# A change to a kernel

A Trainium2 kernel in Tile for eight cores. Each change is traced through the code before it is run; then its result is given, and at the end why.

## The inputs

From the reference program:

~~~python
D_MODEL = 1024
BATCH = 1
SEQ = 1024
DEPTH = 1
GRID_W = 64
CTX_LEN = 256
NA_HEADS = 8
NA_DH = 64
NA_W = NA_HEADS * NA_DH
NA_KH = 8
NA_KW = 16
GDN_HEADS = 4
GDN_DK = 128
GDN_DV = 128
GDN_W = GDN_HEADS * GDN_DV
GDN_QKV_W = 2 * GDN_HEADS * GDN_DK + GDN_W
GDN_CHUNK = 64
CONV_K = 5
ROPE_AXIS_DIM = GDN_DK // 2
ROPE_BASE = 10000.0
EPS = 1e-6
MIX_W = NA_W + GDN_W
IN_WIDTHS = (NA_W, NA_W, NA_W, NA_W, GDN_QKV_W, GDN_W, 2 * GDN_HEADS, 2 * GDN_HEADS)
IN_DIM = sum(IN_WIDTHS)
IN_SPLITS = tuple(int(s) for s in np.cumsum(IN_WIDTHS)[:-1])
kernel_name = 'hybrid_natten_gdn_diffusion_block'
_drawn_inputs = setup_float32
def setup_float32(seed: int = 0) -> dict:
    key = jax.random.key(0)
    ks = jax.random.split(key, 16)
    f32 = jnp.float32
    nrm = lambda kk, shape, s: jax.random.normal(kk, shape, f32) * s
    x = nrm(ks[0], (BATCH, SEQ, D_MODEL), 1.0)
    c = nrm(ks[1], (BATCH, D_MODEL), 1.0)
    ctx = nrm(ks[2], (BATCH, CTX_LEN, D_MODEL), 1.0)
    c_ctx = nrm(ks[3], (D_MODEL,), 1.0)
    w_ada = nrm(ks[4], (DEPTH, D_MODEL, 3 * D_MODEL), 0.5 * D_MODEL ** -0.5)
    b_ada = nrm(ks[5], (DEPTH, 3 * D_MODEL), 0.01)
    g_pre = 1.0 + nrm(ks[6], (DEPTH, D_MODEL), 0.02)
    g_post = 1.0 + nrm(ks[7], (DEPTH, D_MODEL), 0.02)
    w_in = nrm(ks[8], (DEPTH, D_MODEL, IN_DIM), D_MODEL ** -0.5)
    conv_w = nrm(ks[9], (DEPTH, CONV_K, GDN_QKV_W), CONV_K ** -0.5)
    rpb = nrm(ks[10], (DEPTH, NA_HEADS, 2 * NA_KH - 1, 2 * NA_KW - 1), 0.1)
    A_log = jnp.log(jax.random.uniform(ks[11], (DEPTH, 2, GDN_HEADS), f32, 1.0, 16.0))
    dt = jnp.exp(jax.random.uniform(ks[12], (DEPTH, 2, GDN_HEADS), f32,
                                    math.log(1e-3), math.log(1e-1)))
    dt_bias = dt + jnp.log(-jnp.expm1(-dt))
    gdn_norm_w = 1.0 + nrm(ks[13], (DEPTH, GDN_DV), 0.02)
    w_out = nrm(ks[14], (DEPTH, MIX_W, D_MODEL), MIX_W ** -0.5)
    return {'x': x, 'c': c, 'ctx': ctx, 'c_ctx': c_ctx, 'w_ada': w_ada, 'b_ada': b_ada,
            'g_pre': g_pre, 'g_post': g_post, 'w_in': w_in, 'conv_w': conv_w, 'rpb': rpb,
            'A_log': A_log, 'dt_bias': dt_bias, 'gdn_norm_w': gdn_norm_w, 'w_out': w_out}
def setup_float32(seed=0):
    import zlib
    import numpy as np
    out = dict(_drawn_inputs(seed))
    spreads = {}
    factors = {'b_ada': 4.821, 'g_pre': 6.551, 'g_post': 8.0, 'rpb': 8.0, 'gdn_norm_w': 8.0}
    for name, (base, spread) in spreads.items():
        noise = np.random.default_rng([zlib.crc32(name.encode()), seed]).standard_normal(out[name].shape)
        drawn = base * np.exp(spread * noise) if base else spread * noise
        out[name] = jnp.asarray(drawn.astype(out[name].dtype))
    for name, factor in factors.items():
        out[name] = (out[name] * factor).astype(out[name].dtype)
    return out
def setup_inputs():
    return {k: jnp.asarray(v).astype(jnp.bfloat16) for k, v in setup_float32(0).items()}
~~~

## The kernel

This version passes the check below. Parts that the changes do not touch are left out, as marked.

~~~python
import numpy as np
import ml_dtypes
from concourse import mybir
import concourse.bass as bass
from concourse.libnrt import get_dma_mask_from_physical, logical_to_physical_core_id
from concourse.kernels.custom_comms.mesh import (
    tile_mesh_allgather_device,
    tile_mesh_alltoall_device,
)
AF = mybir.ActivationFunctionType
ALU = mybir.AluOpType
AX = mybir.AxisListType
BF = mybir.dt.bfloat16
HF = mybir.dt.float16
F32 = mybir.dt.float32
NEG = -1.0e30
G8 = [list(range(8))]
KSET = [(0, 4), (0, 4), (0, 5), (1, 6), (2, 7), (3, 8), (4, 8), (4, 8)]
LEVELS = [1, 2, 4, 8, 16, 32, 64]
def input_shard_spec():
    a8 = ("core_a", "core_b", "hbm")
    return {"w_ada": (None, None, a8), "x": (None, a8, None), "ctx": (None, a8, None)}
def _bf(a):
    return np.ascontiguousarray(np.asarray(a, np.float32).astype(ml_dtypes.bfloat16))
def _hf(a):
    return np.ascontiguousarray(np.asarray(a, np.float32).astype(np.float16))
def _mkap(ap, dims):
    from concourse.ap import AP
    return AP(tensor=ap.tensor, offset=ap.offset, ap=dims)
def _peers(arm):
    base = arm.logical - arm.logical % 8
    def to(r):
        ph = logical_to_physical_core_id(base + r, arm.node_id_4)
        return ph % 8, get_dma_mask_from_physical(int(arm) % 128, ph)
    return arm.logical % 8, to
def _arrivals(arm):
    base = arm.logical - arm.logical % 8
    me = int(arm) % 128
    return sum(bin(get_dma_mask_from_physical(logical_to_physical_core_id(base + q, arm.node_id_4), me)).count("1") for q in range(8))
def _tables():
# ... lines 41 to 53 left out
    C = np.concatenate([np.cos(ar), np.cos(ar), np.cos(ac), np.cos(ac)], 1)
    S = np.concatenate([-np.sin(ar), np.sin(ar), -np.sin(ac), np.sin(ac)], 1)
# ... lines 56 to 61 left out
    tri = (j[:, None] <= j[None, :]).astype(np.float32)
    t["tri"] = tri
    sel = np.zeros((10, 10, 128), np.float32)
    for n in range(10):
        sel[n, n] = 16.0
# ... lines 67 to 87 left out
def kernel(tc, ins, outs):
    nc = tc.nc
    out = outs[0]
    T = _tables()
    D = {k: nc.inline_tensor(v, name="tb_" + k) for k, v in T.items()}
    sy = nc.sync
    from contextlib import ExitStack
    with ExitStack() as es:
# ... lines 96 to 98 left out
        dp = es.enter_context(tc.tile_pool(name="dp", bufs=1, space=bass.MemoryType.DRAM))
        tmp = es.enter_context(tc.sbuf_pool(name="tmp", bufs=1))
        def bank(dt=F32, name="b"):
            return ps.tile([128, 512 if dt == F32 else 1024], dt, name=name, tag="b")
        def t_(shape, dt=HF, name=None, tag=None):
            return sb.tile(shape, dt, name=name, tag=tag or name)
        aq = nc.scalar
        cb = t_([128, 384], BF, name="cb")
        sy.dma_start(out=cb[:], in_=D["cb"][:, :])
        identb, revb, negm = cb[:, 0:128], cb[:, 128:256], cb[:, 256:384]
# ... lines 109 to 115 left out
        sy.dma_start(out=wada[:], in_=ins["w_ada"][0].rearrange("(k p) n -> p k n", p=128))
        xt = t_([128, 1024], BF, name="xt")
        sy.dma_start(out=xt[:], in_=ins["x"][0])
        ct = t_([32, 1024], BF, name="ct")
        sy.dma_start(out=ct[:], in_=ins["ctx"][0])
        ch = t_([128, 704], name="ch")
        ident, rev = ch[:, 0:128], ch[:, 128:256]
        lmask = ch[:, 256:704].rearrange("p (l c) -> p l c", l=7)
        sy.dma_start(out=ch[:], in_=D["ch"][:, :])
        pid = sy.partition_id()
        dr = sy.snap(pid % 2)
        hd = sy.snap(pid // 2)
        pid_v = nc.vector.partition_id()
        dr_v = nc.vector.snap(pid_v % 2)
# ... lines 130 to 134 left out
        bcol = nc.vector.snap(dr_v * 4 + pid_v // 2)
        wv = ins["w_in"][0].rearrange("(k p) n -> p k n", p=128)
        wg = t_([128, 8, 3, 128], BF, name="wg")
        cwr = t_([15, 128], BF, name="cwr")
        gpr = t_([8, 128], BF, name="gpr")
        alog = t_([128, 2], BF, name="alog")
        def ldg(s):
            sy.dma_start(out=wg[:, :, s, :], in_=wv[:, :, bass.ds(hd * 128 + (2048 + 512 * s), 128)])
        sy.dma_start(out=alog[:, 0:1], in_=ins["A_log"][0].rearrange("d h -> (d h)")[bass.ds(dr * 4 + hd, 1)].partition_broadcast(128))
        sy.dma_start(out=alog[:, 1:2], in_=ins["dt_bias"][0].rearrange("d h -> (d h)")[bass.ds(dr * 4 + hd, 1)].partition_broadcast(128))
        ldg(1)
        for s in range(3):
            sy.dma_start(out=cwr[s * 5:(s + 1) * 5, :], in_=ins["conv_w"][0, :, bass.ds(hd * 128 + 512 * s, 128)])
        sy.dma_start(out=gpr[:], in_=ins["g_post"][0].rearrange("(k p) -> k p", p=128))
        ldg(0)
        ldg(2)
        perm = t_([128, 128], name="perm")
        sy.dma_start(out=perm[:], in_=D["perm"][bass.ds(dr, 1)].rearrange("o p n -> (o p) n"))
        dirf = t_([128, 130], F32, name="dirf")
        sy.dma_start(out=dirf[:], in_=D["dirf"][bass.ds(dr, 1)].rearrange("o p n -> (o p) n"))
        permf = dirf[:, 0:128]
# ... lines 156 to 163 left out
        ones_b = t_([128, 128], name="ones_b")
# ... lines 165 to 168 left out
        scr = dp.tile([1, 640], BF, name="scr")
        Brev = t_([128, 14, 64], BF, name="Brev")
        sel = t_([10, 1280], name="sel")
        nmask = t_([128, 12, 128], BF, name="nmask")
        def warm(n, rhs):
            wm = bank(F32, "wm")
            w = rhs.shape[-1]
            for _ in range(n):
                last = nc.tensor.matmul(wm[:, 0:w], identb, rhs, start=True, stop=True)
            return last
# ... lines 179 to 183 left out
        def pt_(shape, name, dt=F32):
            return sb.tile(shape, dt, name=name)
# ... lines 186 to 207 left out
        junk = tmp.tile([128, 1024], BF, name="junk", tag="junk", bufs=2)
        junk2 = tmp.tile([128, 1024], BF, name="junkb", tag="junk", bufs=2)
        nc.scalar.activation(out=junk[:, 0:512], in_=xt[:, 0:512], func=AF.Square, accum_out=ss[:, 0:1])
        nc.vector.scalar_tensor_tensor(out=junk2[:, 0:512], in0=xt[:, 512:1024], scalar=1.0, in1=xt[:, 512:1024],
                                       op0=ALU.mult, op1=ALU.mult, accum_out=ss[:, 1:2])
        cwp = bank(F32, "cwp")
        nc.tensor.matmul(cwp[:, 0:15], cwr[:], identb[0:15, 0:15], start=True, stop=True)
        gpp = bank(BF, "gpp")
        nc.tensor.transpose(gpp[:, 0:8], gpr[:], identb[0:8, 0:8])
        rsx = t_([128, 1], F32, name="rsx")
        rsc = t_([32, 1], F32, name="rsc")
        nc.scalar.activation(out=junk[0:32, 512:1024], in_=ct[:, 0:512], func=AF.Square, accum_out=ss[0:32, 2:3])
        nc.vector.scalar_tensor_tensor(out=junk2[0:32, 512:1024], in0=ct[:, 512:1024], scalar=1.0, in1=ct[:, 512:1024],
                                       op0=ALU.mult, op1=ALU.mult, accum_out=ss[0:32, 3:4])
# ... lines 222 to 229 left out
        pX = [ps2.tile([128, 1024], F32, name=f"pX{i}", tag="na") for i in range(2)]
        pC = bank(F32, "pC")
        def px_(k):
            return pX[k // 2 % 2][:, (k // 4 * 2 + k % 2) * 128:(k // 4 * 2 + k % 2) * 128 + 128]
# ... lines 234 to 238 left out
        madd = t_([128, 24, 2], F32, name="madd")
# ... lines 240 to 258 left out
        with tc.collective(replica_groups=G8, sems=5, stream="hT", shared_outs=[h[:] for h in hT] + [hTc[:]]) as cc:
# ... lines 260 to 267 left out
                cc.wait_inc(cc.sems[h], incs[h], acquire=[hT[h][:]])
            cc.wait_inc(cc.sems[4], incs[4], acquire=[hTc[:]])
        wqk = t_([128, 8, 128], BF, name="wqk")
        wtm = t_([128, 8, 208], BF, name="wtm")
        ropet = t_([128, 1024], name="ropet")
        tri = t_([128, 128], F32, name="tri")
        gnw = t_([128, 128], BF, name="gnw")
        wout = t_([128, 8, 1024], BF, name="wout")
        with tc.issue_after(trig.ins):
            for w_ in (wqk, wtm, ropet, tri, gnw, wout, nmask, sel):
                nc.gpsimd.memset(w_[(slice(0, 1),) + (slice(None),) + (slice(0, 1),) * (len(w_.shape) - 2)], 0.0)
            nc.gpsimd.dma_start(out=scr[:, :], in_=zpad[:])
        sy.dma_start(out=wtm[:, :, 0:64], in_=wv[:, :, bass.ds(pid * 64 + 1024, 64)])
        sy.dma_start(out=wtm[:, :, 80:144], in_=wv[:, :, bass.ds(pid * 64 + 1536, 64)])
        sy.dma_start(out=wtm[:, :, 144:208], in_=wv[:, :, bass.ds(pid * 64 + 3584, 64)])
        sy.dma_start(out=wtm[:, :, 64:80], in_=wv[:, :, 4096:4112])
        rope = ropet[:].rearrange("p (t a c) -> p t a c", t=2, a=4)
        sy.dma_start(out=ropet[:], in_=D["rope"][bass.ds(dr, 1)].rearrange("o p n -> (o p) n"))
        sy.dma_start(out=wqk[:, :, 0:64], in_=wv[:, :, bass.ds(pid * 64, 64)])
        sy.dma_start(out=wqk[:, :, 64:128], in_=wv[:, :, bass.ds(pid * 64 + 512, 64)])
        sy.dma_start(out=tri[:], in_=D["tri"][:, :])
        sy.dma_start(out=gnw[:], in_=ins["gdn_norm_w"][0].partition_broadcast(128))
        sy.dma_start(out=scr[0, 48:48 + 465], in_=ins["rpb"][0, bass.ds(pid, 1)].rearrange("o a b -> o (a b)"))
        sy.dma_start(out=sel[:], in_=D["sel"][:, :])
        sy.dma_start(out=nmask[:], in_=D["nmask"][:, :, :])
        for a2 in range(2):
            off = 48 + (-6 - (1 - a2) + 7) * 31 + (0 - 63 + 15)
            src = _mkap(scr[0, off:off + 1], [[1, 64], [31, 14], [1, 64]])
            sy.dma_start(out=Brev[a2 * 64:(a2 + 1) * 64, :, :], in_=src)
        sy.dma_start(out=wout[:], in_=ins["w_out"][0].rearrange("(k p) n -> p k n", p=128))
        wd = t_([128, 15, 128], name="wd")
        es2 = ExitStack()
        es2.enter_context(tc.issue_after(hsd.ins))
        cw = t_([128, 15], F32, name="cw")
        nc.vector.tensor_copy(out=cw[:], in_=cwp[:, 0:15])
        for a in (5, 6, 7, 8, 9, 0, 1, 2, 3, 4, 10, 11, 12, 13, 14):
            nc.vector.tensor_scalar(out=wd[:, a, :], in0=ident, scalar1=cw[:, a:a + 1], scalar2=None, op0=ALU.mult)
        al = pt_([128, 2], "al")
        nc.vector.tensor_copy(out=al[:], in_=alog[:])
        ggc = pt_([128, 8], "ggc")
        nc.vector.tensor_tensor(out=ggc[:], in0=gpp[:, 0:8], in1=madd[:, 16:24, 0], op=ALU.mult)
        gdg = t_([128, 8, 128], name="gdg")
        for k in range(8):
            nc.vector.tensor_scalar(out=gdg[:, k, :], in0=ident[:], scalar1=ggc[:, k:k + 1], scalar2=None, op0=ALU.mult)
        grow = t_([128, 1024], F32, name="grow")
        for h in range(2):
            pg = bank(F32, "pg")
            nc.tensor.matmul(pg[:, :], ones_b[:], gdg[:, 4 * h:4 * h + 4, :].rearrange("p a b -> p (a b)"), start=True, stop=True)
            nc.vector.tensor_copy(out=grow[:, h * 512:(h + 1) * 512], in_=pg[:, :])
        es2.close()
        eA = pt_([128, 1], "eA")
        nc.scalar.activation(out=eA[:], in_=al[:, 0:1], func=AF.Exp)
        sil = pt_([128, 1], "sil")
        nc.scalar.activation(out=sil[:], in_=eA[:], func=AF.Silu)
        Xm = [t_([128, 7, 5, 128], name=f"Xm{g}") for g in range(2)]
        Dm = [t_([128, 5, 128], name=f"Dm{g}") for g in range(2)]
        DT = [t_([128, 5, 128], name=f"DT{g}") for g in range(2)]
# ... lines 325 to 334 left out
        O = t_([128, 3, 4, 128], name="O")
        R = t_([128, 3, 4, 128], name="R")
        C = t_([128, 3, 2, 128], name="C")
        def chunk(s, n, d):
            if n < 2:
                v = C[:, s, bass.ds(d * (1 - 2 * n) + n, 1), :]
            else:
                a = (n - 2) % 4
                v = (O if n < 6 else R)[:, s, bass.ds(d * (3 - 2 * a) + a, 1), :]
            return v.rearrange("p a b -> p (a b)")
        def QN(n, d):
            return chunk(0, n, d)
        ec = [0]
        def evac(out, in_):
            if ec[0] % 2 == 0:
                nc.scalar.copy(out=out, in_=in_)
            else:
                nc.vector.tensor_copy(out=out, in_=in_)
            ec[0] += 1
        def hx(k, lo, n):
            return hT[k // 2][:, lo:lo + n, k % 2, :]
        def proj_own():
            pj = {s: bank(F32, f"pj{s}") for s in (1, 0, 2)}
            for k in range(8):
                for s in (1, 0, 2):
                    nc.tensor.matmul(pj[s][:].rearrange("p (a b) -> p a b", b=128), wg[:, k, s, :], hT[k // 2][:, bass.ds(dr_t * 4, 4), k % 2, :], start=k == 0, stop=k == 7)
            for s in (1, 0, 2):
                evac(rawx[:, s, 2:514], pj[s][:])
        def proj_c(s, dst):
            pj = bank(F32, "pj")
            for k in range(8):
                nc.tensor.matmul(pj[:, 0:256], wg[:, k, s, :], hc[:, k, :], start=k == 0, stop=k == 7)
            evac(dst, pj[:, 0:256])
        def conv(s, ctx):
            pc = bank(F32, "pc")
            raw, dst, ln = (rawc, C, 2) if ctx else (rawx, O, 4)
            for a in range(ln):
                for tap in range(5):
                    nc.tensor.matmul(pc[:, a * 128:(a + 1) * 128], raw[:, s, a * 128 + tap:a * 128 + tap + 128], wd[:, s * 5 + tap, :], start=tap == 0, stop=tap == 4)
            nc.scalar.activation(out=dst[:, s], in_=pc[:, 0:ln * 128].rearrange("p (a b) -> p a b", b=128), func=AF.Silu)
        zs = t_([128, 8, 128], name="zs")
        ba = t_([128, 10, 16], F32, name="ba")
        tokl = [None]
        def tokproj(n):
            pz = bank(F32, "pz")
            w = 80 if n < 2 else 208
            pzv = pz[:, 0:2 * w].rearrange("p (a c) -> p a c", a=2)
            for a in range(2):
                for k in range(8):
                    h = hc[:, k, a * 128:(a + 1) * 128] if n < 2 else hT[k // 2][:, n + a - 2, k % 2, :]
                    tokl[0] = nc.tensor.matmul(pz[:, a * w:(a + 1) * w], h, wtm[:, k, 0:w], start=k == 0, stop=k == 7)
            if n >= 2:
                nc.scalar.activation(out=zs[:, n - 2:n, :], in_=pzv[:, :, 80:208], func=AF.Silu)
            for a in range(2):
                t, last, o = (a, 1, 0) if n < 2 else (n + a - 2, 7, 2)
                nc.vector.tensor_copy(out=ba[:, bass.ds(dr_v * (last - 2 * t) + (t + o), 1), :], in_=pzv[:, a:a + 1, 64:80])
            nc.vector.tensor_copy(out=Vaug[:, n:n + 2, :], in_=pzv[:, :, 0:64])
        sk = t_([128, 3, 4], F32, name="sk")
        def sumsq(src, dst, n, mul):
            for a in range(n):
                jk = tmp.tile([128, 128], HF, name="jk", tag="jk", bufs=2)
                nc.scalar.activation(out=jk[:], in_=src[:, a, :], func=AF.Square, accum_out=dst[:, a:a + 1])
            nc.vector.tensor_scalar(out=dst[:, 0:n], in0=dst[:, 0:n], scalar1=mul, scalar2=mul * 1e-6, op0=ALU.mult, op1=ALU.add)
            nc.gpsimd.tensor_tensor(out=dst[:, 0:n], in0=dst[:, 0:n], in1=nhalf[:, 0:n], op=ALU.pow)
        def l2n(src, dst, n):
            for a in range(n):
                nc.vector.tensor_scalar(out=src[:, a, :], in0=src[:, a, :], scalar1=dst[:, a:a + 1], scalar2=None, op0=ALU.mult)
        def do_rope(xv):
            r1_ = tmp.tile([128, 4, 128], HF, name="r1_", tag="r1_", bufs=2)
            r2_ = tmp.tile([128, 4, 128], HF, name="r2_", tag="r2_", bufs=2)
            nc.vector.tensor_tensor(out=r1_[:], in0=xv, in1=rope[:, 0, :, :], op=ALU.mult)
            xw = xv.rearrange("p a (x h d) -> p (a x) h d", x=2, h=2)
            sw = rope[:, 1, :, :].rearrange("p a (x h d) -> p (a x) h d", x=2, h=2)
            rw = r2_[:].rearrange("p a (x h d) -> p (a x) h d", x=2, h=2)
            for h in range(2):
                nc.vector.tensor_tensor(out=rw[:, :, h, :], in0=xw[:, :, 1 - h, :], in1=sw[:, :, h, :], op=ALU.mult)
            nc.vector.tensor_tensor(out=xv, in0=r1_[:], in1=r2_[:], op=ALU.add)
        qa = t_([64, 1024], name="qa")
        ka = t_([64, 1280], name="ka")
        def na_proj(g):
            n = 512 if g < 2 else 256
            pj = bank(F32, "pj")
            for k in range(8):
                if g < 2:
                    nc.tensor.matmul(pj[:].rearrange("p (a b) -> p a b", b=128), wqk[:, k, :], hx(k, 4 * g, 4), start=k == 0, stop=k == 7)
                else:
                    nc.tensor.matmul(pj[:, 0:256], wqk[:, k, :], hc[:, k, :], start=k == 0, stop=k == 7)
            if g < 2:
                nc.scalar.mul(out=qa[:, g * 512:g * 512 + n], in_=pj[0:64, 0:n], mul=0.125)
            nc.vector.tensor_copy(out=ka[:, g * 512:g * 512 + n], in_=pj[64:128, 0:n])
# ... lines 425 to 432 left out
        nc.vector.tensor_scalar(out=rawx[:, :, 0:2], in0=phv[:, :, 0:2], scalar1=dirf[:, 128:129], scalar2=None, op0=ALU.mult)
        nc.vector.tensor_scalar(out=rawx[:, :, 514:516], in0=phv[:, :, 2:4], scalar1=dirf[:, 129:130], scalar2=None, op0=ALU.mult)
        hc = t_([128, 8, 256], name="hc")
        nc.vector.tensor_copy(out=hc[:].rearrange("p k (s c) -> p s k c", c=32), in_=hTc[:])
        conv(1, False)
        conv(0, False)
        conv(2, False)
        proj_c(1, rawc[:, 1, 2:258])
        proj_c(2, rawc[:, 2, 2:258])
        sumsq(O[:, 1], sk[:, 1], 4, 1.0)
        sumsq(O[:, 0], sk[:, 0], 4, 128.0)
        do_rope(O[:, 1])
        do_rope(O[:, 0])
        conv(1, True)
        conv(2, True)
        l2n(O[:, 1], sk[:, 1], 4)
        l2n(O[:, 0], sk[:, 0], 4)
        with tc.collective(replica_groups=G8, sems=1, stream="pair", shared_outs=[R[:]]) as cc:
            for arm in tc.SwitchCoreId([mybir.EngineType.Pool], n=512):
                r, to = _peers(arm)
                pp, mm = to(r ^ 1)
                cc.remote_dma(R[:], O[:], remote_sem=cc.sems[0], pid=pp, routing_id=arm.pa.rid, dma_engine_mask=mm)
                cc.wait_inc(cc.sems[0], bin(mm).count("1"), acquire=[R[:]])
        for n in range(0, 10, 2):
            tokproj(n)
        Bq = t_([128, 12, 128], BF, name="Bq")
        Brv = Brev[:].rearrange("p (d b) c -> p d (b c)", b=2)
        for (lo, hi, src0) in ((0, 4, 0), (4, 7, 4), (7, 11, 1), (11, 12, 5)):
            pb = bank(F32, "pb")
            n = (hi - lo) * 128
            with tc.issue_after(tokl[0].ins):
                nc.tensor.matmul(pb[:, 0:n], revb, Brv[:, src0:src0 + hi - lo, :].rearrange("p a b -> p (a b)"), start=True, stop=False)
            nc.tensor.matmul(pb[:, 0:n], identb, nmask[:, lo:hi, :].rearrange("p a b -> p (a b)"), start=False, stop=True)
            nc.scalar.copy(out=Bq[:, lo:hi, :], in_=pb[:, 0:n].rearrange("p (a b) -> p a b", b=128))
        sumsq(C[:, 1], sk[:, 2], 2, 1.0)
        l2n(C[:, 1], sk[:, 2], 2)
        kqT = t_([128, 10, 2, 128], name="kqT")
        kp = t_([128, 10, 128], name="kp")
        vp = t_([128, 10, 128], name="vp")
        def pqpp(lo):
            pq = bank(F32, "pq")
            w = 2 if lo else 1
            for n in (lo, lo + 1):
                c = (n - lo) * w * 128
                nc.tensor.matmul(pq[:, c:c + 128], chunk(1, n, dr_t), perm[:], start=True, stop=True)
                if lo:
                    nc.tensor.matmul(pq[:, c + 128:c + 256], chunk(0, n, dr_t), perm[:], start=True, stop=True)
            evac(kqT[:, lo:lo + 2, 0:w, :], pq[:, 0:w * 256].rearrange("p (a w b) -> p a w b", a=2, w=w))
            pp_ = bank(F32, "pp")
            for n in (lo, lo + 1):
                nc.tensor.matmul(pp_[:, (n - lo) * 128:(n - lo + 1) * 128], perm[:], chunk(1, n, dr_t), start=True, stop=True)
                nc.tensor.matmul(pp_[:, (n - lo + 2) * 128:(n - lo + 3) * 128], perm[:], chunk(2, n, dr_t), start=True, stop=True)
            nc.vector.tensor_copy(out=kp[:, lo:lo + 2, :], in_=pp_[:, 0:256].rearrange("p (a b) -> p a b", b=128))
            nc.scalar.copy(out=vp[:, lo:lo + 2, :], in_=pp_[:, 256:512].rearrange("p (a b) -> p a b", b=128))
        AQ = t_([128, 10, 2, 128], name="AQ")
        dec = t_([128, 10, 128], name="dec", tag="xx0")
        def mk_AQ(n):
            pk = bank(F32, "pkk")
            w = 2 if n >= 2 else 1
            nc.tensor.matmul(pk[:, 0:w * 128], kqT[:, n, 0, :], kqT[:, n, 0:w, :].rearrange("p a b -> p (a b)"), start=True, stop=True)
            nc.vector.scalar_tensor_tensor(out=AQ[:, n, 0:w, :], in0=pk[:, 0:w * 128].rearrange("p (a b) -> p a b", b=128), scalar=beta[:, n:n + 1],
                                           in1=dec[:, n:n + 1, :].to_broadcast([128, w, 128]), op0=ALU.mult, op1=ALU.mult)
# ... lines 495 to 497 left out
        qd = t_([128, 10, 128], name="qd", tag="xx7")
# ... lines 499 to 504 left out
        def na_geo(i):
            j0, j1 = KSET[i]
            nk = j1 - j0
            b0 = (j0 - i + 3) if i in (0, 1, 6, 7) else 7 + (j0 - i + 2)
            return j0, nk, b0, nk * 128 + 256
        Ps, PTs = {}, {}
        def na_S(i):
            j0, nk, b0, W = na_geo(i)
            pS = ps2.tile([128, 1024], F32, name="pSc", tag="na")
            qi = qa[:, i * 128:(i + 1) * 128]
            nc.tensor.matmul(pS[:, 0:512], identb, Bq[:, b0:b0 + 4, :].rearrange("p a b -> p (a b)"), start=True, stop=False)
            nc.tensor.matmul(pS[:, 0:512], qi, ka[:, j0 * 128:j0 * 128 + 512], start=False, stop=True)
            if nk == 5:
                nc.tensor.matmul(pS[:, 512:640], qi, ka[:, j0 * 128 + 512:j0 * 128 + 640], start=True, stop=False)
                nc.tensor.matmul(pS[:, 512:640], identb, Bq[:, b0 + 4, :], start=False, stop=True)
            nc.tensor.matmul(pS[:, nk * 128:W], qi, ka[:, 1024:1280], start=True, stop=True)
            nc.vector.tensor_reduce(out=nm[:, i:i + 1], in_=pS[:, 0:W], axis=AX.X, op=ALU.max, negate=True)
            P = tmp.tile([128, 896], HF, name="P", tag="P", bufs=2)
            nc.scalar.activation(out=P[:, 0:W], in_=pS[:, 0:W], func=AF.Exp, bias=nm[:, i:i + 1], accum_out=sums[:, i:i + 1])
            Ps[i] = P
        def na_T(i):
            j0, nk, b0, W = na_geo(i)
            pT = bank(HF, "pTt")
            for a in range(nk + 2):
                nc.tensor.transpose(pT[:, a * 128:(a + 1) * 128], Ps[i][:, a * 128:(a + 1) * 128], ident)
            PT = tmp.tile([128, 896], HF, name="PT", tag="PT", bufs=2)
            if i % 2:
                nc.vector.tensor_copy(out=PT[:, 0:W], in_=pT[:, 0:W])
            else:
                nc.scalar.copy(out=PT[:, 0:W], in_=pT[:, 0:W])
            PTs[i] = PT
        def na_O(i):
            j0, nk, b0, W = na_geo(i)
            PT = PTs[i]
            pO = bank(F32, "pO")
            vch = [j0 + a + 2 for a in range(nk)] + [0, 1]
            for a, vc in enumerate(vch):
                nc.tensor.matmul(pO[:, 0:64], PT[:, a * 128:(a + 1) * 128], Vaug[:, vc, :], start=a == 0, stop=a == nk + 1)
            nc.vector.reciprocal(out=rcp[:, i:i + 1], in_=sums[:, i:i + 1])
            nc.vector.scalar_tensor_tensor(out=ani[:, i:i + 1, 0:64], in0=pO[:, 0:64].unsqueeze(1), scalar=rcp[:, i:i + 1], in1=zs[:, i:i + 1, 0:64], op0=ALU.mult, op1=ALU.mult)
        def half(ap, b, par):
            return ap.rearrange("p (n t b) -> p t n b", t=2, b=b)[:, par]
        def halves(ap, b, par):
            return ap.rearrange("p a (n t b) -> p t (a n) b", t=2, b=b)[:, par]
        def inv_X(l, b, g):
            px = bank(F32, "px")
            for a in range(5):
                nc.tensor.matmul(px[:, a * 64:(a + 1) * 64].rearrange("p (n b) -> p n b", b=b), AQ[:, g * 5 + a, 0, :], half(Dm[g][:, a, :], b, 0), start=True, stop=True)
            nc.vector.tensor_tensor(out=halves(Xm[g][:, l], b, 0), in0=px[:, 0:320].rearrange("p (n b) -> p n b", b=b),
                                    in1=lm5[:, l].rearrange("p a (n b) -> p (a n) b", b=b), op=ALU.mult)
# ... lines 555 to 569 left out
        ZT = t_([128, 10, 128], name="ZT", tag="rawx")
        Mt = t_([128, 10, 128], name="Mt", tag="wada")
        QT = t_([128, 10, 128], name="QT")
        def v5(p, lo, hi):
            return p[:, lo * 128:hi * 128].rearrange("p (a b) -> p a b", b=128)
        def yz1(g):
            lo, hi = g * 5, g * 5 + 5
            p1 = ps2.tile([128, 1024], F32, name="p1", tag="na")
            for n in range(lo, hi):
                nc.tensor.matmul(p1[:, (n - lo) * 128:(n - lo + 1) * 128], Dm[g][:, n - lo, :], bkd[:, n, :], start=True, stop=True)
            nc.scalar.copy(out=Yt[:, lo:hi, :], in_=v5(p1, 0, 5))
            lx = max(lo, 2)
            p3 = ps2.tile([128, 1024], F32, name="p3", tag="na")
            for n in range(lx, hi):
                nc.tensor.matmul(p3[:, (n - lo) * 128:(n - lo + 1) * 128], Dm[g][:, n - lo, :], qkT[:, n, :], start=True, stop=True)
            nc.vector.tensor_copy(out=ZT[:, lx:hi, :], in_=v5(p3, lx - lo, 5))
        def yz2(g):
            lo, hi = g * 5, g * 5 + 5
            lx = max(lo, 2)
            p2 = ps2.tile([128, 1024], F32, name="p2", tag="na")
            for n in range(lo, hi):
                nc.tensor.matmul(p2[:, (n - lo) * 128:(n - lo + 1) * 128], nkg[:, n, :], Yt[:, n, :], start=True, stop=True)
            nc.scalar.copy(out=Mt[:, lo:hi, :], in_=v5(p2, 0, 5))
            p4 = ps2.tile([128, 1024], F32, name="p4", tag="na")
            for n in range(lx, hi):
                o = p4[:, (n - lo) * 128:(n - lo + 1) * 128]
                nc.tensor.matmul(o, nkg[:, n, :], ZT[:, n, :], start=True, stop=False)
                nc.tensor.matmul(o, qd[:, n, :], perm[:], start=False, stop=True)
            nc.vector.tensor_copy(out=QT[:, lx:hi, :], in_=v5(p4, lx - lo, 5))
        St = [t_([128, 128], name=f"St{n}") for n in range(10)]
        def scan(n):
            if n < 9:
                pS = bank(F32, "pS")
                nc.tensor.matmul(pS[:, 0:128], Yt[:, n, :], vp[:, n, :], start=True, stop=n == 0)
                if n:
                    nc.tensor.matmul(pS[:, 0:128], Mt[:, n, :], St[n][:], start=False, stop=True)
                    nc.vector.scalar_tensor_tensor(out=St[n + 1][:], in0=St[n][:], scalar=gl[:, n:n + 1], in1=pS[:, 0:128], op0=ALU.mult, op1=ALU.add)
                else:
                    nc.vector.tensor_copy(out=St[n + 1][:], in_=pS[:, 0:128])
            if n >= 2:
                po = bank(F32, "po")
                nc.tensor.matmul(po[:, 0:128], ZT[:, n, :], vp[:, n, :], start=True, stop=False)
                nc.tensor.matmul(po[:, 0:128], QT[:, n, :], St[n][:], start=False, stop=True)
                nc.scalar.copy(out=agi[:, bass.ds(dr_a * (7 - 2 * (n - 2)) + n - 2, 1), :], in_=po[:, 0:128].unsqueeze(1))
        na_proj(0)
        bsel = pt_([128, 20], "bsel")
        nc.vector.tensor_copy(out=bsel[:, 0:10].unsqueeze(2), in_=ba[:, :, bass.ds(bcol, 1)])
        nc.vector.tensor_copy(out=bsel[:, 10:20].unsqueeze(2), in_=ba[:, :, bass.ds(bcol + 8, 1)])
        gps = bank(F32, "gps")
        nc.tensor.matmul(gps[:, 0:20], permf, bsel[:], start=True, stop=True)
        beta = pt_([128, 10], "beta")
        nc.scalar.activation(out=beta[:], in_=gps[:, 0:10], func=AF.Tanh, scale=0.5)
        nc.vector.tensor_scalar(out=beta[:], in0=beta[:], scalar1=0.5, scalar2=0.5, op0=ALU.mult, op1=ALU.add)
        sp = pt_([128, 10], "sp")
        nc.scalar.activation(out=sp[:], in_=gps[:, 10:20], func=AF.Softplus, bias=al[:, 1:2])
        na_proj(1)
        na_proj(2)
        gg = pt_([128, 10], "gg")
        nc.vector.tensor_scalar(out=gg[:], in0=sp[:], scalar1=eA[:, 0:1], scalar2=-1.0, op0=ALU.mult, op1=ALU.mult)
        pqpp(0)
        pqpp(2)
        gp = bank(F32, "gp")
        nc.tensor.matmul(gp[0:10, 32:160], gg[:], tri[:], start=True, stop=True)
        nc.tensor.matmul(gp[:, 0:10], tri[:], gg[:], start=True, stop=True)
        nc.tensor.matmul(gp[:, 16:26], ones_f[:], gg[:], start=True, stop=True)
        hl = t_([10, 2, 128], name="hl")
# ... lines 636 to 642 left out
        nc.scalar.activation(out=gl[:], in_=gp[:, 16:26], func=AF.Exp)
        ek = pt_([128, 10], "ek")
        nc.vector.tensor_tensor(out=ek[:], in0=gp[:, 16:26], in1=ngc[:], op=ALU.add)
        nc.scalar.activation(out=ek[:], in_=ek[:], func=AF.Exp)
        na_S(0)
        pqpp(4)
        kk2 = pt_([128, 10], "kk2")
        nc.vector.tensor_tensor(out=kk2[:], in0=ek[:], in1=beta[:], op=ALU.mult)
        kk3 = pt_([128, 10], "kk3")
        nc.vector.tensor_scalar(out=kk3[:], in0=eg[:], scalar1=-1.0, scalar2=None, op0=ALU.mult)
        def mk_dec(lo, hi):
            pd = bank(F32, "pd")
            for n in range(lo, hi):
                o = pd[:, (n - lo) * 128:(n - lo + 1) * 128]
                nc.tensor.matmul(o, sel[:, n * 128:(n + 1) * 128], hl[:, 0, :], start=True, stop=False)
                nc.tensor.matmul(o, sel[:, n * 128:(n + 1) * 128], hl[:, 1, :], start=False, stop=False)
                nc.tensor.matmul(o, identb, negm, start=False, stop=True)
            for n in range(lo, hi):
                nc.scalar.activation(out=dec[:, n, :], in_=pd[:, (n - lo) * 128:(n - lo + 1) * 128], func=AF.Exp, bias=ngc[:, n:n + 1])
        mk_dec(0, 3)
        pqpp(6)
        mk_dec(3, 6)
        pqpp(8)
        egp = bank(F32, "egp")
        nc.tensor.matmul(egp[:, 0:10], permf, eg[:], start=True, stop=True)
        egn = pt_([128, 10], "egn")
        nc.vector.tensor_copy(out=egn[:], in_=egp[:, 0:10])
        for n in range(10):
            nc.gpsimd.tensor_scalar(out=bkd[:, n, :], in0=kp[:, n, :], scalar1=kk2[:, n:n + 1], scalar2=None, op0=ALU.mult)
            nc.gpsimd.tensor_scalar(out=nkg[:, n, :], in0=kp[:, n, :], scalar1=kk3[:, n:n + 1], scalar2=None, op0=ALU.mult)
        for n in range(5):
            mk_AQ(n)
        na_S(1)
        na_T(0)
        mk_dec(6, 8)
        mk_dec(8, 10)
        na_O(0)
        for n in range(5, 10):
            mk_AQ(n)
        for n in range(2, 10):
            nc.vector.tensor_scalar(out=qd[:, n, :], in0=QN(n, dr_v), scalar1=egn[:, n:n + 1], scalar2=None, op0=ALU.mult)
        fill = {0: (lambda: na_S(2), lambda: (na_T(1), na_O(1))),
                1: (lambda: na_S(3), lambda: (na_T(2), na_O(2))),
                2: (lambda: na_S(4), lambda: (na_T(3), na_O(3))),
                3: (lambda: na_S(5), lambda: (na_T(4), na_O(4))),
                4: (lambda: na_S(6), lambda: (na_T(5), na_O(5))),
                5: (lambda: na_S(7), lambda: (na_T(6), na_O(6))),
                6: (lambda: None, lambda: (na_T(7), na_O(7))),
                7: (lambda: yz1(0), lambda: None),
                8: (lambda: yz2(0), lambda: (scan(0), scan(1)))}
        for t in range(9):
            if t < 7:
                inv_X(t, LEVELS[t], 0)
# ... lines 696 to 715 left out
        py = [ps2.tile([128, 1024], F32, name=f"py{i}", tag="na") for i in range(2)]
        def out_na(h, m):
            nc.tensor.matmul(py[h][:, 0:512], mixT[:, m, :], wout[:, m, h * 512:(h + 1) * 512], start=m == 0, stop=False)
# ... lines 719 to 753 left out
        def gate(i):
            nc.vector.tensor_tensor(out=mg[i][:], in0=po[i][:, 0:256].rearrange("p (a b) -> p a b", b=128), in1=gz[:, 2 * i:2 * i + 2, :], op=ALU.mult)
        gate(1)
        for i in range(2):
            for h in range(2):
                jk = tmp.tile([128, 128], HF, name="jko", tag="jk", bufs=2)
# ... lines 760 to 778 left out
        for h in range(2):
            junk = tmp.tile([128, 1024], BF, name="junk3", tag="junk", bufs=2)
# ... lines 781 to 787 left out
        NP = 4
        resb = [t_([128, 1024 // NP], BF, name=f"resb{c}") for c in range(NP)]
        fin = [t_([128, 8, 1024 // NP], BF, name=f"fin{c}", tag=f"hT{c}") for c in range(NP)]
        for c in range(NP):
            cs = slice(c * (1024 // NP), (c + 1) * (1024 // NP))
            res = tmp.tile([128, 1024 // NP], HF, name="res", tag="res", bufs=1)
# ... lines 794 to 808 left out
~~~

## The check

Each version is built for the chip and then run in the instruction-level simulator with its race detector on. The run must end, and the outputs must be finite and agree with the reference within bounds. A version can fail by a data race, a semaphore race, a deadlock, NaN or inf, wrong values, a read of memory that it has not written, or a refusal by the build. The simulator fills memory that was never written with NaN and refuses most reads of bytes that still belong to an earlier tile. Tile gives a tile its slot at its first write; tiles of one tag take their slots in the order in which the code first writes them, while other ready work may be reordered; a deadlock over slots is found when the kernel is built.

## Change 1, to the kernel above

~~~diff
--- before.py
+++ after.py
@@ -140,14 +140,19 @@
         alog = t_([128, 2], BF, name="alog")
         def ldg(s):
             sy.dma_start(out=wg[:, :, s, :], in_=wv[:, :, bass.ds(hd * 128 + (2048 + 512 * s), 128)])
-        sy.dma_start(out=alog[:, 0:1], in_=ins["A_log"][0].rearrange("d h -> (d h)")[bass.ds(dr * 4 + hd, 1)].partition_broadcast(128))
-        sy.dma_start(out=alog[:, 1:2], in_=ins["dt_bias"][0].rearrange("d h -> (d h)")[bass.ds(dr * 4 + hd, 1)].partition_broadcast(128))
         ldg(1)
+        ldg(0)
+        ldg(2)
+        wtm = t_([128, 8, 208], BF, name="wtm")
+        sy.dma_start(out=wtm[:, :, 0:64], in_=wv[:, :, bass.ds(pid * 64 + 1024, 64)])
+        sy.dma_start(out=wtm[:, :, 80:144], in_=wv[:, :, bass.ds(pid * 64 + 1536, 64)])
+        sy.dma_start(out=wtm[:, :, 144:208], in_=wv[:, :, bass.ds(pid * 64 + 3584, 64)])
+        sy.dma_start(out=wtm[:, :, 64:80], in_=wv[:, :, 4096:4112])
         for s in range(3):
             sy.dma_start(out=cwr[s * 5:(s + 1) * 5, :], in_=ins["conv_w"][0, :, bass.ds(hd * 128 + 512 * s, 128)])
         sy.dma_start(out=gpr[:], in_=ins["g_post"][0].rearrange("(k p) -> k p", p=128))
-        ldg(0)
-        ldg(2)
+        sy.dma_start(out=alog[:, 0:1], in_=ins["A_log"][0].rearrange("d h -> (d h)")[bass.ds(dr * 4 + hd, 1)].partition_broadcast(128))
+        sy.dma_start(out=alog[:, 1:2], in_=ins["dt_bias"][0].rearrange("d h -> (d h)")[bass.ds(dr * 4 + hd, 1)].partition_broadcast(128))
         perm = t_([128, 128], name="perm")
         sy.dma_start(out=perm[:], in_=D["perm"][bass.ds(dr, 1)].rearrange("o p n -> (o p) n"))
         dirf = t_([128, 130], F32, name="dirf")
@@ -210,10 +215,6 @@
         nc.scalar.activation(out=junk[:, 0:512], in_=xt[:, 0:512], func=AF.Square, accum_out=ss[:, 0:1])
         nc.vector.scalar_tensor_tensor(out=junk2[:, 0:512], in0=xt[:, 512:1024], scalar=1.0, in1=xt[:, 512:1024],
                                        op0=ALU.mult, op1=ALU.mult, accum_out=ss[:, 1:2])
-        cwp = bank(F32, "cwp")
-        nc.tensor.matmul(cwp[:, 0:15], cwr[:], identb[0:15, 0:15], start=True, stop=True)
-        gpp = bank(BF, "gpp")
-        nc.tensor.transpose(gpp[:, 0:8], gpr[:], identb[0:8, 0:8])
         rsx = t_([128, 1], F32, name="rsx")
         rsc = t_([32, 1], F32, name="rsc")
         nc.scalar.activation(out=junk[0:32, 512:1024], in_=ct[:, 0:512], func=AF.Square, accum_out=ss[0:32, 2:3])
@@ -268,19 +269,14 @@
                 cc.wait_inc(cc.sems[h], incs[h], acquire=[hT[h][:]])
             cc.wait_inc(cc.sems[4], incs[4], acquire=[hTc[:]])
         wqk = t_([128, 8, 128], BF, name="wqk")
-        wtm = t_([128, 8, 208], BF, name="wtm")
         ropet = t_([128, 1024], name="ropet")
         tri = t_([128, 128], F32, name="tri")
         gnw = t_([128, 128], BF, name="gnw")
         wout = t_([128, 8, 1024], BF, name="wout")
         with tc.issue_after(trig.ins):
-            for w_ in (wqk, wtm, ropet, tri, gnw, wout, nmask, sel):
+            for w_ in (wqk, ropet, tri, gnw, wout, nmask, sel):
                 nc.gpsimd.memset(w_[(slice(0, 1),) + (slice(None),) + (slice(0, 1),) * (len(w_.shape) - 2)], 0.0)
             nc.gpsimd.dma_start(out=scr[:, :], in_=zpad[:])
-        sy.dma_start(out=wtm[:, :, 0:64], in_=wv[:, :, bass.ds(pid * 64 + 1024, 64)])
-        sy.dma_start(out=wtm[:, :, 80:144], in_=wv[:, :, bass.ds(pid * 64 + 1536, 64)])
-        sy.dma_start(out=wtm[:, :, 144:208], in_=wv[:, :, bass.ds(pid * 64 + 3584, 64)])
-        sy.dma_start(out=wtm[:, :, 64:80], in_=wv[:, :, 4096:4112])
         rope = ropet[:].rearrange("p (t a c) -> p t a c", t=2, a=4)
         sy.dma_start(out=ropet[:], in_=D["rope"][bass.ds(dr, 1)].rearrange("o p n -> (o p) n"))
         sy.dma_start(out=wqk[:, :, 0:64], in_=wv[:, :, bass.ds(pid * 64, 64)])
@@ -295,6 +291,10 @@
             src = _mkap(scr[0, off:off + 1], [[1, 64], [31, 14], [1, 64]])
             sy.dma_start(out=Brev[a2 * 64:(a2 + 1) * 64, :, :], in_=src)
         sy.dma_start(out=wout[:], in_=ins["w_out"][0].rearrange("(k p) n -> p k n", p=128))
+        cwp = bank(F32, "cwp")
+        nc.tensor.matmul(cwp[:, 0:15], cwr[:], identb[0:15, 0:15], start=True, stop=True)
+        gpp = bank(BF, "gpp")
+        nc.tensor.transpose(gpp[:, 0:8], gpr[:], identb[0:8, 0:8])
         wd = t_([128, 15, 128], name="wd")
         es2 = ExitStack()
         es2.enter_context(tc.issue_after(hsd.ins))
@@ -304,16 +304,6 @@
             nc.vector.tensor_scalar(out=wd[:, a, :], in0=ident, scalar1=cw[:, a:a + 1], scalar2=None, op0=ALU.mult)
         al = pt_([128, 2], "al")
         nc.vector.tensor_copy(out=al[:], in_=alog[:])
-        ggc = pt_([128, 8], "ggc")
-        nc.vector.tensor_tensor(out=ggc[:], in0=gpp[:, 0:8], in1=madd[:, 16:24, 0], op=ALU.mult)
-        gdg = t_([128, 8, 128], name="gdg")
-        for k in range(8):
-            nc.vector.tensor_scalar(out=gdg[:, k, :], in0=ident[:], scalar1=ggc[:, k:k + 1], scalar2=None, op0=ALU.mult)
-        grow = t_([128, 1024], F32, name="grow")
-        for h in range(2):
-            pg = bank(F32, "pg")
-            nc.tensor.matmul(pg[:, :], ones_b[:], gdg[:, 4 * h:4 * h + 4, :].rearrange("p a b -> p (a b)"), start=True, stop=True)
-            nc.vector.tensor_copy(out=grow[:, h * 512:(h + 1) * 512], in_=pg[:, :])
         es2.close()
         eA = pt_([128, 1], "eA")
         nc.scalar.activation(out=eA[:], in_=al[:, 0:1], func=AF.Exp)
@@ -374,7 +364,6 @@
             nc.scalar.activation(out=dst[:, s], in_=pc[:, 0:ln * 128].rearrange("p (a b) -> p a b", b=128), func=AF.Silu)
         zs = t_([128, 8, 128], name="zs")
         ba = t_([128, 10, 16], F32, name="ba")
-        tokl = [None]
         def tokproj(n):
             pz = bank(F32, "pz")
             w = 80 if n < 2 else 208
@@ -382,7 +371,7 @@
             for a in range(2):
                 for k in range(8):
                     h = hc[:, k, a * 128:(a + 1) * 128] if n < 2 else hT[k // 2][:, n + a - 2, k % 2, :]
-                    tokl[0] = nc.tensor.matmul(pz[:, a * w:(a + 1) * w], h, wtm[:, k, 0:w], start=k == 0, stop=k == 7)
+                    nc.tensor.matmul(pz[:, a * w:(a + 1) * w], h, wtm[:, k, 0:w], start=k == 0, stop=k == 7)
             if n >= 2:
                 nc.scalar.activation(out=zs[:, n - 2:n, :], in_=pzv[:, :, 80:208], func=AF.Silu)
             for a in range(2):
@@ -411,12 +400,13 @@
             nc.vector.tensor_tensor(out=xv, in0=r1_[:], in1=r2_[:], op=ALU.add)
         qa = t_([64, 1024], name="qa")
         ka = t_([64, 1280], name="ka")
+        napl = [None]
         def na_proj(g):
             n = 512 if g < 2 else 256
             pj = bank(F32, "pj")
             for k in range(8):
                 if g < 2:
-                    nc.tensor.matmul(pj[:].rearrange("p (a b) -> p a b", b=128), wqk[:, k, :], hx(k, 4 * g, 4), start=k == 0, stop=k == 7)
+                    napl[0] = nc.tensor.matmul(pj[:].rearrange("p (a b) -> p a b", b=128), wqk[:, k, :], hx(k, 4 * g, 4), start=k == 0, stop=k == 7)
                 else:
                     nc.tensor.matmul(pj[:, 0:256], wqk[:, k, :], hc[:, k, :], start=k == 0, stop=k == 7)
             if g < 2:
@@ -434,18 +424,33 @@
         nc.vector.tensor_scalar(out=rawx[:, :, 514:516], in0=phv[:, :, 2:4], scalar1=dirf[:, 129:130], scalar2=None, op0=ALU.mult)
         hc = t_([128, 8, 256], name="hc")
         nc.vector.tensor_copy(out=hc[:].rearrange("p k (s c) -> p s k c", c=32), in_=hTc[:])
+        for n in range(2, 10, 2):
+            tokproj(n)
+        tokproj(0)
+        bsel = pt_([128, 20], "bsel")
+        nc.vector.tensor_copy(out=bsel[:, 0:10].unsqueeze(2), in_=ba[:, :, bass.ds(bcol, 1)])
+        nc.vector.tensor_copy(out=bsel[:, 10:20].unsqueeze(2), in_=ba[:, :, bass.ds(bcol + 8, 1)])
         conv(1, False)
         conv(0, False)
+        sumsq(O[:, 1], sk[:, 1], 4, 1.0)
+        do_rope(O[:, 1])
         conv(2, False)
+        sumsq(O[:, 0], sk[:, 0], 4, 128.0)
+        do_rope(O[:, 0])
+        l2n(O[:, 1], sk[:, 1], 4)
         proj_c(1, rawc[:, 1, 2:258])
         proj_c(2, rawc[:, 2, 2:258])
-        sumsq(O[:, 1], sk[:, 1], 4, 1.0)
-        sumsq(O[:, 0], sk[:, 0], 4, 128.0)
-        do_rope(O[:, 1])
-        do_rope(O[:, 0])
+        gps = bank(F32, "gps")
+        nc.tensor.matmul(gps[:, 0:20], permf, bsel[:], start=True, stop=True)
+        beta = pt_([128, 10], "beta")
+        nc.scalar.activation(out=beta[:], in_=gps[:, 0:10], func=AF.Tanh, scale=0.5)
+        nc.vector.tensor_scalar(out=beta[:], in0=beta[:], scalar1=0.5, scalar2=0.5, op0=ALU.mult, op1=ALU.add)
         conv(1, True)
         conv(2, True)
-        l2n(O[:, 1], sk[:, 1], 4)
+        sp = pt_([128, 10], "sp")
+        nc.scalar.activation(out=sp[:], in_=gps[:, 10:20], func=AF.Softplus, bias=al[:, 1:2])
+        gg = pt_([128, 10], "gg")
+        nc.vector.tensor_scalar(out=gg[:], in0=sp[:], scalar1=eA[:, 0:1], scalar2=-1.0, op0=ALU.mult, op1=ALU.mult)
         l2n(O[:, 0], sk[:, 0], 4)
         with tc.collective(replica_groups=G8, sems=1, stream="pair", shared_outs=[R[:]]) as cc:
             for arm in tc.SwitchCoreId([mybir.EngineType.Pool], n=512):
@@ -453,19 +458,28 @@
                 pp, mm = to(r ^ 1)
                 cc.remote_dma(R[:], O[:], remote_sem=cc.sems[0], pid=pp, routing_id=arm.pa.rid, dma_engine_mask=mm)
                 cc.wait_inc(cc.sems[0], bin(mm).count("1"), acquire=[R[:]])
-        for n in range(0, 10, 2):
-            tokproj(n)
+        sumsq(C[:, 1], sk[:, 2], 2, 1.0)
+        l2n(C[:, 1], sk[:, 2], 2)
+        na_proj(0)
         Bq = t_([128, 12, 128], BF, name="Bq")
         Brv = Brev[:].rearrange("p (d b) c -> p d (b c)", b=2)
         for (lo, hi, src0) in ((0, 4, 0), (4, 7, 4), (7, 11, 1), (11, 12, 5)):
             pb = bank(F32, "pb")
             n = (hi - lo) * 128
-            with tc.issue_after(tokl[0].ins):
+            with tc.issue_after(napl[0].ins):
                 nc.tensor.matmul(pb[:, 0:n], revb, Brv[:, src0:src0 + hi - lo, :].rearrange("p a b -> p (a b)"), start=True, stop=False)
             nc.tensor.matmul(pb[:, 0:n], identb, nmask[:, lo:hi, :].rearrange("p a b -> p (a b)"), start=False, stop=True)
             nc.scalar.copy(out=Bq[:, lo:hi, :], in_=pb[:, 0:n].rearrange("p (a b) -> p a b", b=128))
-        sumsq(C[:, 1], sk[:, 2], 2, 1.0)
-        l2n(C[:, 1], sk[:, 2], 2)
+        ggc = pt_([128, 8], "ggc")
+        nc.vector.tensor_tensor(out=ggc[:], in0=gpp[:, 0:8], in1=madd[:, 16:24, 0], op=ALU.mult)
+        gdg = t_([128, 8, 128], name="gdg")
+        for k in range(8):
+            nc.vector.tensor_scalar(out=gdg[:, k, :], in0=ident[:], scalar1=ggc[:, k:k + 1], scalar2=None, op0=ALU.mult)
+        grow = t_([128, 1024], F32, name="grow")
+        for h in range(2):
+            pg = bank(F32, "pg")
+            nc.tensor.matmul(pg[:, :], ones_b[:], gdg[:, 4 * h:4 * h + 4, :].rearrange("p a b -> p (a b)"), start=True, stop=True)
+            nc.vector.tensor_copy(out=grow[:, h * 512:(h + 1) * 512], in_=pg[:, :])
         kqT = t_([128, 10, 2, 128], name="kqT")
         kp = t_([128, 10, 128], name="kp")
         vp = t_([128, 10, 128], name="vp")
@@ -611,23 +625,6 @@
                 nc.tensor.matmul(po[:, 0:128], ZT[:, n, :], vp[:, n, :], start=True, stop=False)
                 nc.tensor.matmul(po[:, 0:128], QT[:, n, :], St[n][:], start=False, stop=True)
                 nc.scalar.copy(out=agi[:, bass.ds(dr_a * (7 - 2 * (n - 2)) + n - 2, 1), :], in_=po[:, 0:128].unsqueeze(1))
-        na_proj(0)
-        bsel = pt_([128, 20], "bsel")
-        nc.vector.tensor_copy(out=bsel[:, 0:10].unsqueeze(2), in_=ba[:, :, bass.ds(bcol, 1)])
-        nc.vector.tensor_copy(out=bsel[:, 10:20].unsqueeze(2), in_=ba[:, :, bass.ds(bcol + 8, 1)])
-        gps = bank(F32, "gps")
-        nc.tensor.matmul(gps[:, 0:20], permf, bsel[:], start=True, stop=True)
-        beta = pt_([128, 10], "beta")
-        nc.scalar.activation(out=beta[:], in_=gps[:, 0:10], func=AF.Tanh, scale=0.5)
-        nc.vector.tensor_scalar(out=beta[:], in0=beta[:], scalar1=0.5, scalar2=0.5, op0=ALU.mult, op1=ALU.add)
-        sp = pt_([128, 10], "sp")
-        nc.scalar.activation(out=sp[:], in_=gps[:, 10:20], func=AF.Softplus, bias=al[:, 1:2])
-        na_proj(1)
-        na_proj(2)
-        gg = pt_([128, 10], "gg")
-        nc.vector.tensor_scalar(out=gg[:], in0=sp[:], scalar1=eA[:, 0:1], scalar2=-1.0, op0=ALU.mult, op1=ALU.mult)
-        pqpp(0)
-        pqpp(2)
         gp = bank(F32, "gp")
         nc.tensor.matmul(gp[0:10, 32:160], gg[:], tri[:], start=True, stop=True)
         nc.tensor.matmul(gp[:, 0:10], tri[:], gg[:], start=True, stop=True)
@@ -644,8 +641,6 @@
         ek = pt_([128, 10], "ek")
         nc.vector.tensor_tensor(out=ek[:], in0=gp[:, 16:26], in1=ngc[:], op=ALU.add)
         nc.scalar.activation(out=ek[:], in_=ek[:], func=AF.Exp)
-        na_S(0)
-        pqpp(4)
         kk2 = pt_([128, 10], "kk2")
         nc.vector.tensor_tensor(out=kk2[:], in0=ek[:], in1=beta[:], op=ALU.mult)
         kk3 = pt_([128, 10], "kk3")
@@ -659,37 +654,48 @@
                 nc.tensor.matmul(o, identb, negm, start=False, stop=True)
             for n in range(lo, hi):
                 nc.scalar.activation(out=dec[:, n, :], in_=pd[:, (n - lo) * 128:(n - lo + 1) * 128], func=AF.Exp, bias=ngc[:, n:n + 1])
+        na_proj(1)
+        pqpp(0)
         mk_dec(0, 3)
-        pqpp(6)
+        na_proj(2)
+        pqpp(2)
         mk_dec(3, 6)
-        pqpp(8)
+        pqpp(4)
         egp = bank(F32, "egp")
         nc.tensor.matmul(egp[:, 0:10], permf, eg[:], start=True, stop=True)
         egn = pt_([128, 10], "egn")
         nc.vector.tensor_copy(out=egn[:], in_=egp[:, 0:10])
-        for n in range(10):
+        def mk_bk(n):
             nc.gpsimd.tensor_scalar(out=bkd[:, n, :], in0=kp[:, n, :], scalar1=kk2[:, n:n + 1], scalar2=None, op0=ALU.mult)
             nc.gpsimd.tensor_scalar(out=nkg[:, n, :], in0=kp[:, n, :], scalar1=kk3[:, n:n + 1], scalar2=None, op0=ALU.mult)
+        for n in range(6):
+            mk_bk(n)
         for n in range(5):
             mk_AQ(n)
-        na_S(1)
-        na_T(0)
-        mk_dec(6, 8)
-        mk_dec(8, 10)
-        na_O(0)
-        for n in range(5, 10):
-            mk_AQ(n)
-        for n in range(2, 10):
-            nc.vector.tensor_scalar(out=qd[:, n, :], in0=QN(n, dr_v), scalar1=egn[:, n:n + 1], scalar2=None, op0=ALU.mult)
-        fill = {0: (lambda: na_S(2), lambda: (na_T(1), na_O(1))),
-                1: (lambda: na_S(3), lambda: (na_T(2), na_O(2))),
-                2: (lambda: na_S(4), lambda: (na_T(3), na_O(3))),
-                3: (lambda: na_S(5), lambda: (na_T(4), na_O(4))),
-                4: (lambda: na_S(6), lambda: (na_T(5), na_O(5))),
-                5: (lambda: na_S(7), lambda: (na_T(6), na_O(6))),
-                6: (lambda: None, lambda: (na_T(7), na_O(7))),
-                7: (lambda: yz1(0), lambda: None),
-                8: (lambda: yz2(0), lambda: (scan(0), scan(1)))}
+        def second_a():
+            pqpp(6)
+            mk_dec(6, 8)
+            for n in range(5, 7):
+                mk_AQ(n)
+        def second_b():
+            pqpp(8)
+            mk_dec(8, 10)
+            for n in range(7, 10):
+                mk_AQ(n)
+            for n in range(6, 10):
+                mk_bk(n)
+        def mk_qd():
+            for n in range(2, 10):
+                nc.vector.tensor_scalar(out=qd[:, n, :], in0=QN(n, dr_v), scalar1=egn[:, n:n + 1], scalar2=None, op0=ALU.mult)
+        fill = {0: (second_a, lambda: na_S(0)),
+                1: (second_b, lambda: (na_S(1), na_T(0), na_O(0))),
+                2: (lambda: na_S(2), lambda: (na_T(1), na_O(1))),
+                3: (lambda: na_S(3), lambda: (na_T(2), na_O(2))),
+                4: (lambda: na_S(4), lambda: (na_T(3), na_O(3))),
+                5: (lambda: na_S(5), lambda: (na_T(4), na_O(4), mk_qd())),
+                6: (lambda: na_S(6), lambda: (na_T(5), na_O(5))),
+                7: (lambda: yz1(0), lambda: (na_S(7), na_T(6), na_O(6))),
+                8: (lambda: yz2(0), lambda: (scan(0), scan(1), na_T(7), na_O(7)))}
         for t in range(9):
             if t < 7:
                 inv_X(t, LEVELS[t], 0)
~~~

### Trace

1. Hunks in the diff's order.
 - Loads: `alog` moves later, `ldg(0)`, `ldg(2)` and the four `wtm` DMAs move up.
 - `cwp`/`gpp` (PSUM tag "b") move below the hT collective.
 - `wtm` leaves the memset list.
 - `ggc`, `gdg`, `grow`, `pg` leave the `es2` block and land after `Bq`.
 - `tokl` goes, and `napl` in `na_proj` replaces it.
 - `tokproj`, `bsel`, `gps`, `beta`, `sp`, `gg` move ahead of the pair collective; sumsq, rope and conv interleave differently.
 - `na_proj(0)` moves up, `na_proj(1)`, `na_proj(2)` and `pqpp` move down.
 - `mk_bk`, `mk_qd`, `second_a`, `second_b` are new, and `fill` is shifted (tags "na", "P", "PT", "b", "xx7").

2. Early `wtm`. The DMAs cover columns 0:64, 80:144, 144:208 and 64:80, which is all 208, so `wtm[:, k, 0:w]` with w = 80 or 208 reads only loaded bytes. `pid`, used in the dynamic slices, is set by `pid = sy.partition_id()` above `ldg`. The memset touched one partition and column 0 of each k; dropping it leaves no byte unwritten. gated the load of columns 0:64 behind `trig`, and the load reads only `w_in`. These are plain copies, so the Trainium skill's warning on crossbar transposes beside remote writes (the DMA page) does not apply.

3. `alog`, `cwr`, `gpr`. Does a reader come before its load in code order? `alog` is read by `al`, far below. `cwr` and `gpr` are read by the `cwp` and `gpp` operations, now lower still. `cw` reads `cwp` directly after its matmul. No name is used before its definition in printed lines.

4. PSUM tag "b". The number of slots is on a left-out line. Tag "na" has two live tiles of 4 KiB (`pX`), so at least 4 of the 8 banks, which leaves at most 4 for "b" if "na" is two deep. `gpp` now stays live from before the projections until `ggc` if code order is followed. With 4 slots, `proj_own` needs 3 together, and 3 + 1 = 4. Then `ph`-type tiles need a `pj` back; its `evac` reads only `pj`, so the slot returns. Can `ggc` itself wait on a later bank? It reads `gpp` and `madd[:, 16:24, 0]`; `madd` comes from the modulation part above. No circle appears. `pg` is written after `gpp` is read.

5. `gps` stays live from its matmul to `sp`. In between come `conv(1, True)` and `conv(2, True)`, one `pc` each, closed by a Silu. Peak is `gpp` + `gps` + two `pc` = 4, and one `pc` suffices to progress. `gps` waits for `bsel`, which waits for `ba`; each `pz` is consumed by zs, ba and Vaug copies that ask for no further bank. The chain ends.

6. Contents of `ba`. For n=2, a=0: t=0, last=7, o=2 gives index `dr_v*7+2`: 2 or 9. For n=8, a=1: t=7 gives `-7*dr_v+9`: 9 or 2. `tokproj(0)` gives 0/1 in either order. All ten rows are written before `bsel`. `hc` is copied before `tokproj(0)`. In `pz` the second group's `first_mm` clears bits of the bank, not data (the Trainium skill's PSUM page), and the first group has ended, so its sums stay.

7. Conv chain. `sumsq(O[:, 1])` follows `conv(1, False)`, `do_rope(O[:, 1])` follows, then `l2n`. For O[:, 0] the order is conv, sumsq, rope, l2n. Both l2n calls and `conv(2, False)` precede the remote DMA that reads O. `C[:, 1]` is written by `conv(1, True)` before its sumsq; C is not the shared destination. `sp` takes `al` and `gg` takes `eA`, both written earlier. The number and sequence of `evac` calls is 3, 2, then `pqpp`, as before, and either engine may read PSUM.

8. `napl`. `na_proj(0)` leaves the k=7 matmul in `napl[0]`, so `napl[0].ins` is not None. The `pb` matmul is later in code, so the edge points forward. A remaining `tokl` in a left-out line would be a NameError; all printed uses are gone.

9. Data for the second half. Before the loop `pqpp(0,2,4)` give chunks 0..5, and `mk_dec(0,3)`, `mk_dec(3,6)` give dec 0..5. `mk_bk` for n<6 and `mk_AQ` for n<5 are covered. `second_a`: `pqpp(6)` gives 6,7 and `mk_dec(6, 8)` gives 6,7; AQ 5,6 covered. `second_b`: chunks 8,9, dec 8,9, then AQ 7,8,9 and bk 6..9. `ek`, `kk2`, `kk3`, `ngc` precede.

10. Does group 1's inversion read AQ[5..9] before `second_b` at t=1? `inv_X(l, b, 1)` reads `AQ[:, 5 + a, 0, :]`. Its call is in the left-out loop body. Range 9 with group 0 limited to t < 7 fits a stagger of two, which would start group 1 at t=2, after both entries. The printed lines do not prove the start; they show no earlier one.

11. Rings. "P" has 2 slots: t=0 S0; t=1 S1 then T0; t=2 S2 while P1 is live, two in all, then T1; t=4 S4 with P3; t=7 S7 with P6, then T6; t=8 T7. Never three. Each PT is made in T and read in the following O. "na" at t=7: `yz1(0)` writes p1 and p3, both evacuated, then S7; at t=8 p2 and p4. Each drain reads only its own tile plus SBUF, so no slot circle.

12. `mk_qd` at t=5 writes qd 2..9; `yz2(0)` reads qd 2..4 at t=8. `egn` is ready before the loop, and R by the acquire. `yz1(0)` needs bkd 0..4 and AQ 2..4, made before the loop. `scan(0)` and `scan(1)` need Yt and Mt of group 0: present. `na_S(0)` needs all of qa, ka and Bq that it reads: `na_proj(1)` and `na_proj(2)` come before the loop.

13. `ani[:, 7]` is now written at t=8 instead of t=6. Would the exchange of `ani` be traced before it? Its position is in left-out lines ahead of `py`; an exchange inside the loop before t=8 would miss the chunk. Nothing printed places it there, so this stays open.

14. Weighing. Every printed read has an earlier writer in code order, and the slot chains end. The riskiest new access is group 1's read of AQ[7..9], made only in `second_b`; the closing lines are the `mk_AQ` calls of `fill[1]`, given the stagger. Next is the late `ani[:, 7]`, resting on an unseen exchange position. The forecast is a pass, with those two places as the residual risk.

Verdict before the run: it passes the check (chance of passing: 77 in 100).

### Result

The version passed the check.

## Why change 1 passed

A near version read memory that it had not written, or went out of bounds:

~~~text
concourse.bass_interp.WorkerFailure: Worker process crashed during simulation: 1 (exit code 1), 2 (exit code 1), 3 (exit code 1), 4 (exit code 1), 5 (exit code 1), 6 (exit code 1), 7 (exit code 1), 8 (exit code 1)
Worker 1 raised RuntimeError: Attempt to read data for sbuf tensor kp_1830 (id: 105) accessed memory that's uninitialized
(The other workers' errors are in this exception's `raised`, and on stderr.)
~~~

From that version to this one:

~~~diff
--- before.py
+++ after.py
@@ -666,7 +666,9 @@
         egn = pt_([128, 10], "egn")
         nc.vector.tensor_copy(out=egn[:], in_=egp[:, 0:10])
-        for n in range(10):
+        def mk_bk(n):
             nc.gpsimd.tensor_scalar(out=bkd[:, n, :], in0=kp[:, n, :], scalar1=kk2[:, n:n + 1], scalar2=None, op0=ALU.mult)
             nc.gpsimd.tensor_scalar(out=nkg[:, n, :], in0=kp[:, n, :], scalar1=kk3[:, n:n + 1], scalar2=None, op0=ALU.mult)
+        for n in range(6):
+            mk_bk(n)
         for n in range(5):
             mk_AQ(n)
@@ -681,4 +683,6 @@
             for n in range(7, 10):
                 mk_AQ(n)
+            for n in range(6, 10):
+                mk_bk(n)
         def mk_qd():
             for n in range(2, 10):
~~~

The easiest place to break is the scaling of `kp` into `bkd` and `nkg`. Only `pqpp` writes `kp`, two chunks a call, and the change moves `pqpp(6)` into `second_a` and `pqpp(8)` into `second_b`, which `fill` runs at t=0 and t=1. Before the loop only `pqpp(0)`, `pqpp(2)` and `pqpp(4)` have run, so chunks 0 to 5 exist.

The near version kept `for n in range(10):` ahead of the loop, so its Pool reads of `kp[:, n, :]` for n = 6 to 9 were traced before any write of those chunks. Tile orders a read after writes already traced; here there were none to wait for. The message names `kp_1830` as uninitialized; it prints no chunk, and n = 6 is likely the first.

The passing version ends the early loop at `for n in range(6):` and calls `mk_bk` for `range(6, 10)` in `second_b`, after `pqpp(8)`. In the kernel before the change the full loop was safe because `pqpp(6)` and `pqpp(8)` stood above it. The rule, write before read in traced order, comes from the code and the message. The simulator's refusal of the unwritten read exposes the fault; the pass says nothing further about a chip.

The trace in hindsight. The forecast was right. Step 9 decided it: it counted chunks 0..5 before the loop, 6 and 7 in `second_a`, 8 and 9 in `second_b`, and matched `mk_bk` and `mk_AQ` to them. Step 10 rested on a guessed stagger of two for group 1, and step 13 on the unseen place where `ani` is sent; the pass leaves neither a failure in the checker, without printing those lines. Step 12's need of AQ 2..4 in `yz1(0)` passes through `qkT`, whose definition is left out. Step 4's bank count also rests on an unseen pool size. Step 1 lists tag "xx7", but no step tested its ring.

To carry over. When producer calls are moved from a prologue into later loop fills, recount for each consumer loop left in the prologue which chunks the remaining producers have written, and move the rest of its range behind the moved calls.
